# A change to a kernel

A Trainium2 kernel in raw Bass. Each change is traced through the code before it is run; then its result is given, and at the end why.

## The inputs

From the reference program:

~~~python
D_MODEL = 1024
BATCH = 1
SEQ = 1024
DEPTH = 1
MEM_LEN = 256
MIX_WIDTH = D_MODEL
GDN_HEADS = 4
GDN_HEAD_DIM = 128
GDN_WIDTH = GDN_HEADS * GDN_HEAD_DIM
CFM_WIDTH = MIX_WIDTH - GDN_WIDTH
GDN_SHORT_CONV = 4
CHUNK = 64
CFM_KERNEL = 31
XATTN_HEADS = 4
XATTN_HEAD_DIM = D_MODEL // XATTN_HEADS
D_FF = 2816
FFN_CONV = 3
EPS = 1e-6
IN_COLS = 4 * GDN_WIDTH + 2 * GDN_HEADS + 2 * CFM_WIDTH
HG_HEADS = 8
HG_DK = 128
HG_DV = D_MODEL // HG_HEADS
HG_CHUNK = 64
RET_HEADS = 8
RET_DV = D_MODEL // RET_HEADS
RET_DK = RET_DV // 2
RET_CHUNK = 128
ROPE_BASE = 10000.0
HG_Q = HG_HEADS * HG_DK
HG_V = HG_HEADS * HG_DV
RET_Q = RET_HEADS * RET_DK
RET_V = RET_HEADS * RET_DV
SPLITS = [HG_Q, HG_Q, HG_V, HG_V, RET_Q, RET_Q, RET_V, RET_V, D_MODEL, D_MODEL]
D_IN = sum(SPLITS)
_drawn_inputs = setup_inputs
def setup_inputs(seed=0):
    out = dict(first_inputs(seed))
    for name, value in second_inputs(seed + 1).items():
        if name != "x":
            out[name + "_2"] = value
    return out
def setup_inputs(seed=0):
    import zlib
    import numpy as np
    out = dict(_drawn_inputs(seed))
    spreads = {}
    factors = {'cfm_ln_b': 4.79,
     'ffn_conv_b': 4.028,
     'norm_g_2': 7.528,
     'b_ada_2': 7.663,
     'hg_lb_logits_2': 8.0,
     'hg_norm_g_2': 8.0,
     'ret_norm_g_2': 8.0}
    for name, (base, spread) in spreads.items():
        noise = np.random.default_rng([zlib.crc32(name.encode()), seed]).standard_normal(out[name].shape)
        drawn = base * np.exp(spread * noise) if base else spread * noise
        out[name] = __import__('jax').numpy.asarray(drawn.astype(out[name].dtype))
    for name, factor in factors.items():
        out[name] = (out[name] * factor).astype(out[name].dtype)
    return out
~~~

## The kernel

This version passes the check below. Parts that the changes do not touch are left out, as marked.

~~~python
from contextlib import ExitStack
import numpy as np
import concourse.bass as bass
from concourse import mybir
F32 = mybir.dt.float32
F32R = mybir.dt.float32r
I32 = mybir.dt.int32
ACT = mybir.ActivationFunctionType
ALU = mybir.AluOpType
AX_X = mybir.AxisListType.X
P = 128
D = 1024
T = 1024
NT = T // P
NK = D // P
MEM = 256
NM = MEM // P
STRIP = 2048
SC = STRIP // NK
HALF = STRIP // 2
WC = 2 * SC
EPS = 1e-6
GH, GD = 4, 128
GW = GH * GD
CW = D - GW
CT = CW // P
CTAPS = 31
# ... lines 28 to 33 left out
LEVELS = 7
HH = 8
RDK = 64
N_K, N_V = D // SC, D // SC
N_CFM = 2 * CW // SC
N_GATE = GW // WC
N_QKV = 3 * GW // SC
N_AB = 1
N_OUT = D // WC
N_Q = D // SC
N_FFN = 3 * FG
N_ADA = 3 * D // SC
N_HT = 2 * D // SC
# ... lines 47 to 62 stand in the diff
        _ring, _since = RINGS[_name], len(SLOT)
    for _ in range(_n):
        RAW_AT.append(sum(HALVES))
        HALVES.append(4 if _name in WIDE else 2)
        PART_AT.append(None if _name in UNSPLIT else len(SLOT))
        for _ in range(0 if _name in UNSPLIT else HALVES[-1]):
# ... lines 69 to 76 left out
    def __init__(self, sem, names, ahead=1, base=0):
        self.sem, self.names, self.n, self.ahead = sem, names.split(), len(names.split()), ahead
# ... lines 79 to 88 left out
def after(eng, steps, name, rnd, back=0):
    eng.wait_ge(steps.sem, steps.at(name, rnd) - back * steps.n)
# ... lines 91 to 93 left out
def build(nc, d, out):
    ctx = ExitStack()
    with ctx:
        base = (nc.sbuf_base + 63) // 64 * 64
        top = {"at": base}
        def place(name, shape, dt=F32, at=None):
            at = top if at is None else at
            size = int(np.prod(shape[1:])) * 4
            t = nc.alloc_sbuf_tensor_at(name, shape, dt, offset=at["at"])
            at["at"] += (size + 63) // 64 * 64
            return t
        def sem(name):
            return ctx.enter_context(nc.semaphore(name))
        def scratch(name, shape):
            return nc.dram_tensor(name, shape, F32, kind="Internal").ap()
        ident = place("ident", [P, P])
        ones = place("ones", [P, P])
        spare_at = top["at"]
        upto = place("upto", [P, P])
        low_masks = place("low_masks", [P, LEVELS, P])
# ... lines 114 to 122 left out
        w_raw = place("w_raw", [P, STRIP])
        w_hi = [place(f"w_hi{s}", [P, HALF], F32R) for s in range(4)]
        w_lo = [place(f"w_lo{s}", [P, HALF], F32R) for s in range(4)]
        act_hi_at = top["at"]
        act_hi = place("act_hi", [P, NK, T], F32R)
        act_lo = place("act_lo", [P, NK, T], F32R)
        ab_at = top["at"]
        ab = place("ab", [P, NT, 2 * GH])
        ada_c = place("ada_c", [P, NK])
        kT_at = top["at"]
        kT = place("kT", [P, NK, MEM])
        v_rows = place("v_rows", [P, MEM // P, D])
# ... lines 135 to 141 left out
        pp = [ctx.enter_context(nc.psum_tensor(f"pp{i}", [P, 1024], F32)) for i in range(4)]
        def bank(b):
            return pp[b // 2][:, (b % 2) * 512:(b % 2) * 512 + 512]
# ... lines 145 to 147 left out
        hT_s = scratch("hT_s", [3, D, T])
        z_s = scratch("z_s", [T, ZW])
        mod_s = scratch("mod_s", [1, 3 * D])
        w_loaded = [sem(f"w_loaded{h}") for h in range(2)]
# ... lines 152 to 158 stand in the diff
        def full(t):
            return t[tuple(slice(None) for _ in t.shape)]
# ... lines 161 to 163 left out
        def mixed(x, l, pair=None):
            sz, whole = 1 << l, x[:, :, :]
            first, pairs = (0, 2) if pair is None else (pair, 1)
# ... lines 167 to 169 left out
        def halves_ready(j, n):
            return RAW_AT[j] + n + 2
        def weights_ready(pe, j):
            pe.wait_ge(w_ready, halves_ready(j, HALVES[j]))
# ... lines 174 to 187 left out
        def product_T(pe, j, mt, dst, n=T, frees=True, acts=None, cols=P):
            hn = min(n, 512)
            high, low = acts or (act_hi, act_lo)
# ... lines 191 to 203 left out
        def product_rows(pe, j, t, dst, n=WC, first=False, final=False, acts=None, ks=range(NK)):
            high, low = acts or (act_hi, act_lo)
            per = NK // HALVES[j]
            for k in ks:
                if first and k % per == 0:
                    pe.wait_ge(w_ready, halves_ready(j, k // per + 1))
                for a, w in ((high, w_hi), (high, w_lo), (low, w_hi)):
                    last = pe.matmul(dst, a[:, k, t * P:(t + 1) * P], columns(w, j, k, 0, n),
                                     start=(k == 0 and a is high and w is w_hi), stop=(k == NK - 1 and a is low))
                    if first and k == 0 and a is high and w is w_hi:
                        begin(last)
                if final and k % per == per - 1 and k < NK - 1:
                    release(last)
            return last
# ... lines 218 to 280 left out
            def load(self, act, t):
                s = t % self.slots
                act.dma_start(self.x[s][:, :], self.src[t * P:(t + 1) * P, :]).then_inc(norm_loaded[s], 16)
# ... lines 284 to 289 left out
            def first(self, act, t):
                F = self.F
                F.done(act.activation(self.sq[:, :], self.y[:, t, :], ACT.Square, accum_out=self.small[:, t, 0:1]), "ssy")
                after(act, F, "ssy", t)
                F.done(act.activation(self.small[:, t, 1:2], self.small[:, t, 0:1], ACT.Sqrt, bias=EPS, scale=1.0 / D), "rty")
# ... lines 295 to 311 left out
            def turn(self, pe, t):
                after(pe, self.N, self.unit(), t)
                prior(pe, self.L, "lo1", t - 2)
                for k in range(NK):
                    last = pe.transpose(bank(self.pairs(t)[k // 4])[:, (k % 4) * P:(k % 4 + 1) * P], self.xn[t % 2][:, k * P:(k + 1) * P], ident[:, :])
                self.T.done(last, "turned")
# ... lines 318 to 335 left out
                N.done(dve.scalar_tensor_tensor(xn, self.y[:, t, :], self.small[:, t, 5:6], self.gx[:, :], ALU.mult, ALU.mult), "xn")
# ... lines 337 to 339 left out
            def low(self, dve, t):
                for i in range(2):
                    after(dve, self.H, f"hi{i}", t)
                    self.L.done(dve.tensor_tensor(self.part(act_lo, t, i), self.turned(t, i), self.part(act_hi, t, i).bitcast(F32), ALU.subtract), f"lo{i}")
# ... lines 344 to 350 left out
        def product_half(pe, j, mt, dst, h, frees=False):
            for k in range(NK):
                for w, a in ((w_hi, act_hi), (w_hi, act_lo), (w_lo, act_hi)):
                    last = pe.matmul(dst, columns(w, j, k, mt * P, P), a[:, k, h * 512:(h + 1) * 512],
                                     start=(k == 0 and w is w_hi and a is act_hi), stop=(k == NK - 1 and w is w_lo))
                    if frees:
                        begin(last)
                        frees = False
            return last
        class ProductNorm(Stage):
            barrier = False
            HT = NT // 2
# ... lines 363 to 390 left out
            def act(self, act):
                R, HT = self.norm, self.HT
                R.load_gains(act)
                def keep(k):
                    half, s, i = k // (N_OUT * HT), k // HT % N_OUT, k % HT
                    after(act, self.made, "made", k)
                    self.kept.done(act.activation(self.y[:, half * HT + i, s * WC:(s + 1) * WC], bank(2 * (k % 4)), ACT.Copy), "kept")
# ... lines 398 to 448 left out
        class Queries(Stage):
# ... lines 450 to 466 left out
            def act(self, act):
                R = self.prev.norm
                def keep(j):
                    h, m = j // NK, j % NK
                    after(act, self.pes, "q", j)
                    if h == 0:
                        after(act, R.N, "xn", m)
                        R.stored(act, m)
                    self.acts.done(act.activation(self.qT[:, m, h * 512:(h + 1) * 512], bank(2 * (j % 4)), ACT.Copy), "kept")
# ... lines 476 to 481 left out
        def taps(dve, V, name, rnd, dst, src, w, n, bias=None):
            for j in range(n):
# ... lines 484 to 489 left out
                else:
                    after(dve, V, f"{name}{j - 1}", rnd)
# ... lines 492 to 601 stand in the diff
                    after(dve, A, f"rt{u}", 0)
                    V.done(dve.reciprocal(self.small[:, u, 2:3], self.small[:, u, 1:2]), f"r{u}")
# ... lines 604 to 621 stand in the diff
            def __init__(self):
                super().__init__("mixin")
# ... lines 624 to 637 left out
                self.made = sem("mixin_made")
                self.params, self.ada = sem("mixin_params"), sem("mixin_ada")
                self.an = Steps(sem("mixin_act"), names(["sig0", "src0", "sig1", "sig2", "src1", "sig3", "abt", "abr", "ab0", "ab1"] + [f"silu{r}" for r in range(5)] + ["src2"]
                                                        + [f"silu{r}" for r in range(5, 12)] + ["src3"] + [f"gate{h}" for h in range(self.GATES)]), 0)
                self.glus = Steps(sem("mixin_glu"), names(f"glu{c}" for c in range(CT)), 0)
                self.longs = Steps(sem("mixin_long"), names(f"tap{c}.{j}" for c in range(CT) for j in range(CTAPS)), 0)
                self.shorts = Steps(sem("mixin_short"), names(f"tap{r}.{j}" for r in range(12) for j in range(GTAPS)), 0)
                self.stored = [sem(f"mixin_stored{s}") for s in range(2)]
                self.gate_stored = [sem(f"mixin_gate_stored{s}") for s in range(2)]
            GATES = NT
            GATE_BANKS = (0, 1, 0, 1, 5, 0, 1, 5)
            AB = 2 * CT
            def dst(self, job):
                return pp[job % 3]
# ... lines 652 to 681 left out
            def act(self, act):
# ... lines 683 to 701 left out
                act.wait_ge(self.ada, 16)
                act.activation(ada_c[:, :], self.cc[:, :], ACT.Silu)
                act.wait_ge(self.made, self.AB + 1)
# ... lines 705 to 707 left out
                act.wait_ge(self.made, self.AB + 3)
                turned = self.dst(self.AB)[:, 0:NT * 4 * GH].rearrange("p (t back ab h) -> p t back ab h", t=NT, back=2, ab=2)
                for back in range(2):
                    half = slice(2 * back, 2 * back + 2)
                    A.done(act.activation(ab[:, :, :].rearrange("p t (ab h) -> p t ab h", ab=2)[:, :, :, half], turned[:, :, back, :, half], ACT.Copy), f"ab{back}")
                for r in range(12):
# ... lines 714 to 725 left out
                    if r == 8:
                        self.delta.first_exps(act)
                    if r == 11:
# ... lines 729 to 739 stand in the diff
                        if job >= 3:
                            after(pe, self.glus, f"glu{(job - 3) // 2}", 0)
                        weights_ready(pe, strip + k)
# ... lines 743 to 749 left out
                for r in range(12):
                    j, job = FIRST_STRIP["qkv"] + r // 2, self.rows_of(r)
# ... lines 752 to 812 left out
        def recip_sqrt_refine(dve, A, V, name, rnd, m, y, tmp, extra=1.0):
# ... lines 814 to 821 left out
        class DeltaRule(Stage):
            barrier = False
            def __init__(self, src):
# ... lines 825 to 828 left out
                self.ps = Steps(sem("gdn_p_pe"), "rows ss gb kk kq ct", 0)
# ... lines 830 to 835 left out
                self.oa = Steps(sem("gdn_o_act"), "nwT vn osq on_ln on_y hi", 0)
                self.ov = Steps(sem("gdn_o_dve"), "gg oss om " + recip_sqrt_steps("on") + " oy on og s0 s1 s2 s3 lo", 0)
                self.fs = Steps(sem("gdn_cfm_pe"), "sum sumsq", 0)
# ... lines 839 to 844 stand in the diff
                b = self.buf
                self.ln = src.ln
                self.at["at"] = src.kept + 64
# ... lines 848 to 861 left out
                high, low, late = {"at": act_hi_at + 4 * T * 4}, {"at": act_hi_at + (NK + 4) * T * 4}, {"at": late_at}
# ... lines 863 to 885 left out
                self.loaded, self.gate_loaded = [sem(f"gdn_qkv_loaded{s}") for s in range(2)], [sem(f"gdn_gate_loaded{s}") for s in range(2)]
# ... lines 887 to 893 left out
            def made(self, pe):
                after(pe, self.ov, "lo", NT - 1)
                pe.wait_ge(self.last_dve, 2)
            A_, B_, K_, V_, G_, O1, O2, F_ = range(8)
# ... lines 898 to 907 left out
            def mixed(self, x, l):
# ... lines 909 to 915 stand in the diff
            def by_pair(self, x):
                return x.rearrange("p t (a h) -> p t a h", a=2)
            def sums(self):
# ... lines 919 to 924 stand in the diff
                act.dma_start(self.gn[:, :], d["gdn_norm_g"].broadcast_to((P, GD))).then_inc(self.params, 16)
                act.dma_start(self.bc[:, :], d["ada_cols"]).then_inc(self.params, 16)
            def first_exps(self, act):
# ... lines 928 to 935 left out
                act.activation(sm[:, 2], ab[:, :, GH:2 * GH], ACT.Exp, scale=-1.0).then_inc(self.prep_act, 1)
# ... lines 937 to 962 left out
            def act(self, act):
                P_, I_, O_, F = self.pa, self.ia, self.oa, self.fa
                def load(t):
                    act.dma_start(self.qkv[t % 2][:, :, :], qkvT_s.rearrange("(m p) n -> p m n", p=P)[:, :, t * P:(t + 1) * P]).then_inc(self.loaded[t % 2], 16)
# ... lines 967 to 990 left out
                for r in range(-1, NT + 2):
# ... lines 992 to 1052 left out
                    if state:
                        after(act, self.os, "o", o)
                        O_.done(act.activation(self.osq[:, :, :], self.four(self.O2), ACT.Square), "osq")
                        if o == NT - 1:
# ... lines 1057 to 1062 stand in the diff
                        after(act, O_, "on_ln", o)
# ... lines 1064 to 1080 left out
                    if o == NT - 1:
                        act.wait_ge(self.ada_turned, 1)
                        act.activation(self.mr[:, :], bank(self.F_)[0:3 * NK, 0:P], ACT.Copy).then_inc(self.ada_turned, 1)
# ... lines 1084 to 1094 left out
            def pe(self, pe):
# ... lines 1096 to 1099 left out
                def sums():
# ... lines 1101 to 1103 left out
                    for a, part in enumerate((upto, self.down)):
# ... lines 1105 to 1115 stand in the diff
                        pe.wait_ge(w_loaded[half], (RAW_AT[strip] // 2 + 1) * 16)
                    for m in range(2):
                        for k in range(NK):
                            c = k * SC + m * P
                            last = pe.matmul(bank(self.K_)[:, m:m + 1], w_raw[:, c:c + P], ada_c[:, k:k + 1], start=(k == 0), stop=(k == NK - 1))
                            if m == 1 and k == NK // 2 - 1:
                                last.then_inc(w_ready, 1)
                    last.then_inc(w_ready, 1)
# ... lines 1124 to 1146 left out
                for r in range(-1, NT + 2):
                    p, i, o = r + 1, r, r - 1
                    prep, inv, state = p < NT, 0 <= i < NT, 0 <= o < NT
# ... lines 1150 to 1155 stand in the diff
                    if r == 0:
                        after(pe, self.src.an, f"gate{self.src.GATES - 1}", 0)
                    if prep:
                        pe.wait_ge(self.loaded[p % 2], 16 * (p // 2 + 1))
# ... lines 1160 to 1179 left out
                    if o == NT - 1:
                        pe.wait_ge(self.ada_kept, N_ADA + 1)
                        pe.transpose(bank(self.F_)[0:3 * NK, 0:P], self.mc[:, :], ident[:, :]).then_inc(self.ada_turned, 1)
                    if state:
                        after(pe, self.iv, "u6", o)
                        prior(pe, self.ov, "on", o - 1)
                        for h, dst in enumerate(self.heads(self.O2)):
                            last = pe.matmul(dst, self.kbeg[o % 2][:, h, :], self.U[o % 2][:, self.of(h), :], start=True, stop=True)
# ... lines 1188 to 1193 stand in the diff
                            last = pe.matmul(dst, self.gtb[:, h, :], (upto if h < 2 else self.down)[:, :], start=True, stop=True)
# ... lines 1195 to 1198 left out
                    if state:
                        after(pe, self.oa, "nwT", o)
                        prior(pe, self.ov, "lo", o - 1)
                        for h, dst in enumerate(self.heads(self.O1)):
                            pe.matmul(dst, self.U[o % 2][:, self.of(h), :], self.vb[o % 2][:, h, :], start=True, stop=False)
                            last = pe.matmul(dst, self.nwT[:, h, :], self.S[:, h, :], start=False, stop=True)
# ... lines 1205 to 1210 stand in the diff
                            last = pe.matmul(dst, q[:, GH + h, :], q[:, GH + h, :], start=True, stop=True)
                        PP.done(last, "kk")
# ... lines 1213 to 1218 stand in the diff
                            last = pe.matmul(dst, q[:, GH + h, :], q[:, h, :], start=True, stop=True)
                        PP.done(last, "kq")
# ... lines 1221 to 1226 stand in the diff
                            pe.matmul(dst, self.qeT[o % 2][:, h, :], self.S[:, h, :], start=True, stop=False)
                            last = pe.matmul(dst, self.at_[o % 2][:, h, :], self.vn[:, h, :], start=False, stop=True)
# ... lines 1229 to 1237 left out
                    if state and o < NT - 1:
                        for h, dst in enumerate(self.heads(self.O1)):
                            last = pe.matmul(dst, self.kdec[o % 3][:, h, :], self.vn[:, h, :], start=True, stop=True)
# ... lines 1241 to 1248 stand in the diff
                        y(i, 5)
                    if inv:
# ... lines 1251 to 1256 stand in the diff
                        self.fs.done(last, "sum")
# ... lines 1258 to 1275 left out
            def dve(self, dve):
# ... lines 1277 to 1281 left out
                def sums():
# ... lines 1283 to 1287 left out
                    step(dve, dve.tensor_scalar(self.neg[:, 0, :], upto[:, :], -1.0, 1e30, ALU.add, ALU.mult), wait=False)
# ... lines 1289 to 1307 left out
                        compact(i, l + 1)
# ... lines 1309 to 1315 stand in the diff
                        dve.wait_ge(self.ada_kept, N_ADA)
# ... lines 1317 to 1447 left out
                        F.done(dve.tensor_scalar(self.cr[0][:, :], bank(self.F_)[:, 256:512], 1.0 / CW, EPS, ALU.mult, ALU.add), "v_m")
# ... lines 1449 to 1699 left out
                def first(t):
                    after(act, self.sums, "sum", (FG - 2) * NT + t)
                    N_.first(act, t)
# ... lines 1703 to 1813 left out
            def load(self, act):
                act.dma_start(self.lb[:, 0:2, :], d["lb_cols"]).then_inc(self.loaded, 16)
# ... lines 1816 to 1818 left out
            def first(self, dve):
                lb = self.lb
                dve.wait_ge(self.loaded, 16)
                dve.tensor_tensor(lb[:, 4, :], lb[:, 0, :], lb[:, 1, :], ALU.max).then_inc(self.prep, 1)
                dve.wait_ge(self.prep, 1)
                dve.tensor_tensor(lb[:, 2:4, :], lb[:, 0:2, :], lb[:, 4:5, :].broadcast_to((P, 2, NK)), ALU.subtract).then_inc(self.prep, 1)
# ... lines 1825 to 1954 left out
            def dst(self, u):
                return bank(7 - u % 2)
# ... lines 1957 to 2019 left out
            def load(self, eng, t):
                s = t % 2
                for j in (2, 1, 0):
                    eng.dma_start(self.qkb[s][:, j, :, :], hT_s[j].rearrange("(h p) n -> p h n", p=P)[:, :, t * P:(t + 1) * P]).then_inc(self.loaded[s], 16)
# ... lines 2024 to 2225 left out
            def load(self, act, t):
                s, rows = t % 2, slice(t * P, (t + 1) * P)
                if t == 0:
                    self.units.landed(act, 6)
                act.dma_start(self.qk[s][:, :, :].rearrange("p h e -> p (h e)"), z_s[rows, Z_RQ:Z_RQ + D]).then_inc(self.loaded[s], 16)
                act.dma_start(self.v[s][:, :, :].rearrange("p h e -> p (h e)"), z_s[rows, Z_RV:Z_RV + D]).then_inc(self.loaded[s], 16)
# ... lines 2232 to 2383 left out
        class Closing(Stage):
            HT = NT // 2
# ... lines 2386 to 2417 left out
                def load(t):
                    s, r = t % 2, slice(t * P, (t + 1) * P)
                    act.dma_start(self.rz[s][:, :], z_s[r, Z_RZ:Z_RZ + D]).then_inc(self.loaded[s], 16)
                    if t < self.HT:
                        act.dma_start(self.gb[s][:, :], z_s[r, Z_GB:Z_GB + D]).then_inc(self.loaded[s], 16)
                    act.dma_start(self.on[s][:, :], ob_s[r, :]).then_inc(self.loaded[s], 16)
                    act.dma_start(self.m[s][:, :], ma_s[r, :]).then_inc(self.loaded[s], 16)
# ... lines 2425 to 2480 left out
                def turn(t):
                    after(pe, V, "m", t)
                    if t >= 2:
                        after(pe, V, "lo", t - 2)
                    for j in range(NK):
                        last = pe.transpose(pp[t % 2][:, j * P:(j + 1) * P], self.m[t % 2][:, j * P:(j + 1) * P], ident[:, :])
                    PE.done(last, "turn")
# ... lines 2488 to 2509 left out
            def dve(self, dve):
# ... lines 2511 to 2529 left out
                def low(t):
                    after(dve, A, "hi", t)
                    V.done(tt(act_lo[:, :, t * P:(t + 1) * P], pp[t % 2][:, :].rearrange("p (h e) -> p h e", h=NK),
                              act_hi[:, :, t * P:(t + 1) * P].bitcast(F32), ALU.subtract), "lo")
                def add(k, half, strip, t):
# ... lines 2535 to 2540 left out
                    if k % (N_OUT * self.HT) == 0:
                        dve.wait_ge(self.x_loaded[half], 16)
# ... lines 2543 to 2548 left out
                    self.ndve.done(dve.scalar_tensor_tensor(self.y[:, t, :], self.y[:, t, :], self.small[:, t, 2:3], self.gx[:, :], ALU.mult, ALU.mult), "xn")
# ... lines 2550 to 2567 left out
        ma_s, ob_s = scratch("ma_s", [T, D]), scratch("ob_s", [T, D])
# ... lines 2569 to 2577 stand in the diff
        Attention(xq)
        xo = ProductNorm("xo", FIRST_STRIP["o"], x_s, rows[4], rows[3])
        ffn = Ffn(START2, xo)
# ... lines 2581 to 2583 left out
        hg.barrier = False
# ... lines 2585 to 2588 left out
        def _(sp):
            for r in range(NHALVES):
# ... lines 2591 to 2594 left out
                sp.wait_ge(w_ready, r + 1)
                sp.dma_start(w_raw[:, h * HALF:(h + 1) * HALF], d["weights"][r]).then_inc(w_loaded[h], 16)
        @block.gpsimd
        def _(pool):
# ... lines 2599 to 2604 stand in the diff
                elif j == FIRST_STRIP["z"]:
                    after(pool, ffn.norm.L, "lo1", NT - 1)
                    ffn.norm.settled(pool)
                for i in range(HALVES[j]):
                    r, q = RAW_AT[j] + i, PART_AT[j] + i
                    h, s = r % 2, SLOT[q]
                    raw, hi, lo = w_raw[:, h * HALF:(h + 1) * HALF], w_hi[s][:, :], w_lo[s][:, :]
                    pool.wait_ge(w_loaded[h], (r // 2 + 1) * 16)
                    if USED_BEFORE[q]:
                        pool.wait_ge(w_used, USED_BEFORE[q])
                    pool.tensor_copy(hi, raw).then_inc(w_split, 1)
                    pool.wait_ge(w_split, q + 1)
                    pool.tensor_tensor(lo, raw, hi.bitcast(F32), ALU.subtract).then_inc(w_ready, 1)
        @block.tensor
        def _(pe):
            done = 0
            for st in stages:
                st.pe_first(pe)
                st.pe(pe)
                if st.barrier:
# ... lines 2625 to 2629 left out
        def _(act):
# ... lines 2631 to 2641 left out
        def _(dve):
# ... lines 2643 to 2650 left out
def shape_constants():
    f = np.float32
    i = np.arange(P)
    low = np.zeros((P, LEVELS, P), f)
# ... lines 2655 to 2669 left out
    for j in range(HH // 2):
        for half in range(2):
            rows = slice(half * RDK, (half + 1) * RDK)
# ... lines 2673 to 2681 left out
def weight_stream(w):
    def strips(m, c0, n, width=SC):
        for j in range(n):
            s = m[:, c0 + j * width:c0 + (j + 1) * width].reshape(NK, P, -1).transpose(1, 0, 2)
            o = np.zeros((P, NK, SC), np.float32)
            o[:, :, :s.shape[2]] = s
            yield from o.reshape(P, 2, HALF).transpose(1, 0, 2)
    def wide(m, c0, n):
        for j in range(n):
            s = m[:, c0 + j * WC:c0 + (j + 1) * WC].reshape(NK, P, WC).transpose(1, 0, 2)
            yield from s.reshape(P, 4, HALF).transpose(1, 0, 2)
# ... lines 2693 to 2702 stand in the diff
# ... lines 2703 to 2710 left out
    hq, hf, hi, hz, rq, rk, rv, rz, ga, gb = np.cumsum([0, D, D, D, D, 512, 512, D, D, D])
# ... lines 2712 to 2715 left out
    for half in range(2):
# ... lines 2717 to 2748 left out
~~~

## The check

Each version is built for the chip and then run in the instruction-level simulator with its race detector on. The run must end, and the outputs must be finite and agree with the reference within bounds. A version can fail by a data race, a semaphore race, a deadlock, NaN or inf, wrong values, a read of memory that it has not written, or a refusal by the build. The simulator fills memory that was never written with NaN and refuses most reads of bytes that still belong to an earlier tile.

## Change 1, to the kernel above

~~~diff
--- before.py
+++ after.py
@@ -47,16 +47,22 @@
 N_HI = D // WC
 N_Z = (512 + 512 + 5 * D) // WC
 N_GB = D // WC
-ORDER = [("k", N_K), ("v", N_V), ("cfm", N_CFM), ("ab", N_AB), ("qkv", N_QKV), ("gate", N_GATE), ("ada", N_ADA),
+ADA_JOBS = (0, 2, 2, 2, 2, 1, 1, 1, 1, 0, 0)
+MEM_STRIPS = [("k", j) for j in range(N_K)] + [("v", j) for j in range(N_V)]
+DURING_DELTA, _a = [], 0
+for _r, _n in enumerate(ADA_JOBS[1:]):
+    DURING_DELTA += [(f"mem{_r}", 1)] * (_r < len(MEM_STRIPS)) + [(f"ada{_j}", 1) for _j in range(_a, _a + _n)]
+    _a += _n
+ORDER = [("cfm", N_CFM), ("ab", N_AB), ("qkv", N_QKV), ("gate", N_GATE), *DURING_DELTA,
          ("out", 2 * N_OUT), ("q", 2 * N_Q), ("o", 2 * N_OUT), ("ffn", N_FFN), ("hf_hq", 2 * N_HT),
          ("z", N_HI + N_Z), ("gb_late", N_GB), ("out2", 2 * N_OUT)]
 WIDE = ("gate", "out", "o", "z", "gb_late", "out2")
-UNSPLIT = ("ada",)
+UNSPLIT = [name for name, _ in DURING_DELTA]
 FIRST_STRIP = {}
-RINGS = {"k": (0, 1, 2, 3), "out": (0, 1, 2, 3, 4, 5), "ffn": (0, 1, 2, 3), "z": (4, 5, 2, 3, 0, 1)}
+RINGS = {"cfm": (0, 1, 2, 3), "out": (0, 1, 2, 3, 4, 5), "ffn": (0, 1, 2, 3), "z": (4, 5, 2, 3, 0, 1)}
 HALVES, RAW_AT, PART_AT = [], [], []
 SLOT, USED_BEFORE = [], []
-_ring, _since, _held = RINGS["k"], 0, {}
+_ring, _since, _held = RINGS["cfm"], 0, {}
 for _name, _n in ORDER:
     FIRST_STRIP[_name] = len(HALVES)
     if _name in RINGS:
@@ -152,7 +158,7 @@
         w_split, w_ready, w_used = sem("w_split"), sem("w_ready"), sem("w_used")
         consts_loaded = sem("consts_loaded")
         pe_stage, act_stage, dve_stage = sem("pe_stage"), sem("act_stage"), sem("dve_stage")
-        CONSTS = [(ident, "c_ident"), (ones, "c_ones"), (upto, "c_upto"), (low_masks, "c_low")]
+        CONSTS = [(ones, "c_ones"), (upto, "c_upto"), (low_masks, "c_low")]
         LATE = [(up_masks, "c_up"), (ret_decay, "c_decay"), (ret_xi, "c_xi"), (ret_zeta, "c_zeta"), (ret_gc, "c_gc"),
                 (cos_t, "c_cos"), (sin_t, "c_sin")]
         late_loaded, mod_loaded = sem("late_loaded"), sem("mod_loaded")
@@ -492,110 +498,103 @@
                     ins = dve.scalar_tensor_tensor(dst[:, j:T], src[:, 0:T - j], w(k), dst[:, j:T], ALU.mult, ALU.add)
                 V.done(ins, f"{name}{j}")
         class Front(Stage):
+            barrier = False
             SLOTS = 4
             def __init__(self):
                 super().__init__("front")
                 b = self.buf
-                self.mh, self.ml = b("mh", [P, NK, MEM], F32R), b("ml", [P, NK, MEM], F32R)
-                self.rows = [b(f"mem{s}", [P, D]) for s in range(NM)] + [b(f"x{s}", [P, D]) for s in range(self.SLOTS)]
+                self.rows = [b(f"x{s}", [P, D]) for s in range(self.SLOTS)] + [b(f"mem{s}", [P, D]) for s in range(NM)]
                 self.xn = [b(f"xn{s}", [P, D]) for s in range(2)]
                 self.sq = b("sq", [P, D])
                 self.gx, self.gm = b("gx", [P, D]), b("gm", [P, D])
                 self.small = b("small", [P, NM + NT, 4])
+                self.turned_mem = place("front_turned_mem", [P, NK, MEM], F32, {"at": kT_at + 4 * NK * MEM})
                 self.loaded = [sem(f"front_loaded{s}") for s in range(NM + self.SLOTS)]
-                self.gains = [sem("front_gain_mem"), sem("front_gain_x")]
+                self.gains, self.unit_loaded = [sem("front_gain_x"), sem("front_gain_mem")], sem("front_unit_loaded")
                 names = " ".join
-                self.n = NM + NT
+                self.n = NT + NM
                 self.pn = Steps(sem("front_turned"), names(f"turned{u}" for u in range(self.n)), 0)
-                self.made, self.kept = sem("front_made"), sem("front_kept")
                 an = []
                 for u in range(self.n + 1):
                     an += [f"ss{u}", f"rt{u}"] * (u < self.n) + [f"hi{u - 1}"] * (u > 0)
                 self.an = Steps(sem("front_act"), names(an), 0)
                 vn = []
                 for u in range(self.n + 1):
-                    vn += [f"r{u}", f"xn{u}"] * (u < self.n) + [f"lo{u - 1}"] * (u > 0)
+                    vn += [f"r{u}", f"xn{u}"] * (u < self.n) + [f"lo{u - 1}"] * (0 < u <= NT)
                 self.vn = Steps(sem("front_dve"), names(vn), 0)
             def slot(self, u):
-                return u if u < NM else NM + (u - NM) % self.SLOTS
+                return u % self.SLOTS if u < NT else self.SLOTS + u - NT
             def row(self, u):
                 return self.rows[self.slot(u)][:, :]
             def target(self, high, u):
-                if u < NM:
-                    return (self.mh if high else self.ml)[:, :, u * P:(u + 1) * P]
-                return (act_hi if high else act_lo)[:, :, (u - NM) * P:(u - NM + 1) * P]
+                if u >= NT:
+                    return self.turned_mem[:, :, (u - NT) * P:(u - NT + 1) * P]
+                return (act_hi if high else act_lo)[:, :, u * P:(u + 1) * P]
             def turned(self, u):
-                return pp[u % 2][:, :].rearrange("p (k n) -> p k n", k=NK)
-            def dst(self, strip, m):
-                return bank(4 + (2 * strip + m) % 4)[:, 0:MEM]
+                return pp[2 + u % 2][:, :].rearrange("p (k n) -> p k n", k=NK)
             def act(self, act):
                 A, V, PE = self.an, self.vn, self.pn
                 def load(u):
-                    src = d["mem"][u * P:(u + 1) * P, :] if u < NM else d["x"][(u - NM) * P:(u - NM + 1) * P, :]
+                    src = d["x"][u * P:(u + 1) * P, :] if u < NT else d["mem"][(u - NT) * P:(u - NT + 1) * P, :]
                     act.dma_start(self.row(u), src).then_inc(self.loaded[self.slot(u)], 16)
                 load(0)
-                load(1)
-                act.dma_start(self.gm[:, :], rows[6]).then_inc(self.gains[0], 16)
+                act.dma_start(self.gx[:, :], rows[0]).then_inc(self.gains[0], 16)
+                act.dma_start(full(ident), d["c_ident"]).then_inc(self.unit_loaded, 16)
+                for u in range(1, self.SLOTS):
+                    load(u)
                 for t, name in CONSTS:
                     act.dma_start(full(t), d[name]).then_inc(consts_loaded, 16)
-                load(NM)
-                act.dma_start(self.gx[:, :], rows[0]).then_inc(self.gains[1], 16)
-                for u in range(NM + 1, NM + self.SLOTS):
-                    load(u)
+                act.dma_start(self.gm[:, :], rows[6]).then_inc(self.gains[1], 16)
+                load(NT)
+                load(NT + 1)
                 def squares(u):
-                    act.wait_ge(self.loaded[self.slot(u)], 16 * (1 if u < NM else (u - NM) // self.SLOTS + 1))
+                    act.wait_ge(self.loaded[self.slot(u)], 16 * (u // self.SLOTS + 1 if u < NT else 1))
                     A.done(act.activation(self.sq[:, :], self.row(u), ACT.Square, accum_out=self.small[:, u, 0:1]), f"ss{u}")
                     after(act, A, f"ss{u}", 0)
                     A.done(act.activation(self.small[:, u, 1:2], self.small[:, u, 0:1], ACT.Sqrt, bias=EPS, scale=1.0 / D), f"rt{u}")
                 def high(u):
                     after(act, PE, f"turned{u}", 0)
                     A.done(act.activation(self.target(True, u), self.turned(u), ACT.Copy), f"hi{u}")
-                    if u >= NM and u + self.SLOTS < self.n:
+                    if u + self.SLOTS < NT:
                         load(u + self.SLOTS)
-                def keep(strip):
-                    for m in range(2):
-                        act.wait_ge(self.made, strip * 2 + m + 1)
-                        if strip < N_K:
-                            o = kT[:, 2 * strip + m, :]
-                        else:
-                            o = v_rows[:, m, (strip - N_K) * SC:(strip - N_K + 1) * SC]
-                        act.activation(o, self.dst(strip, m), ACT.Copy).then_inc(self.kept, 1)
                 for u in range(self.n):
                     squares(u)
                     if u >= 1:
                         high(u - 1)
-                    if u >= 4:
-                        keep(u - 4)
                 high(self.n - 1)
-                keep(self.n - 4)
-                keep(self.n - 3)
             def pe(self, pe):
                 A, V, PE = self.an, self.vn, self.pn
                 def turn(u):
                     after(pe, V, f"xn{u}", 0)
-                    if u >= 2:
+                    if u >= NT + 2:
+                        after(pe, A, f"hi{u - 2}", 0)
+                    elif u >= 2:
                         after(pe, V, f"lo{u - 2}", 0)
                     for k in range(NK):
-                        last = pe.transpose(pp[u % 2][:, k * P:(k + 1) * P], self.xn[u % 2][:, k * P:(k + 1) * P], ident[:, :])
+                        last = pe.transpose(pp[2 + u % 2][:, k * P:(k + 1) * P], self.xn[u % 2][:, k * P:(k + 1) * P], ident[:, :])
                     PE.done(last, f"turned{u}")
-                def product(strip):
-                    j = FIRST_STRIP["k"] + strip
-                    weights_ready(pe, j)
-                    for m in range(2):
-                        if strip >= 2:
-                            pe.wait_ge(self.kept, 2 * (strip - 2) + m + 1)
-                        if strip < N_K:
-                            last = product_T(pe, j, m, self.dst(strip, m), n=MEM, frees=(m == 0), acts=(self.mh, self.ml))
-                        else:
-                            last = product_rows(pe, j, m, self.dst(strip, m), n=SC, first=(m == 0), acts=(self.mh, self.ml))
-                        last.then_inc(self.made, 1)
+                def first(k, h):
+                    j = FIRST_STRIP["cfm"] + k
+                    if h == 0:
+                        weights_ready(pe, j)
+                    return product_half(pe, j, 0, self.mixin.dst(k)[:, h * 512:(h + 1) * 512], h, frees=(k == 0 and h == 0))
+                pe.wait_ge(self.unit_loaded, 16)
+                for u in range(NT // 2):
+                    turn(u)
+                after(pe, V, f"lo{NT // 2 - 1}", 0)
+                first(0, 0)
+                turn(4)
+                turn(5)
+                first(1, 0)
+                turn(6)
+                turn(7)
+                after(pe, V, f"lo{NT - 1}", 0)
+                first(0, 1).then_inc(self.mixin.made, 1)
+                turn(NT)
+                turn(NT + 1)
+                first(1, 1).then_inc(self.mixin.made, 1)
                 pe.wait_ge(consts_loaded, 16 * len(CONSTS))
-                turn(0)
-                turn(1)
-                after(pe, V, "lo1", 0)
-                for u in range(NM, self.n):
-                    turn(u)
-                    product(u - NM)
+                after(pe, A, f"hi{self.n - 1}", 0)
             def dve(self, dve):
                 A, V, PE = self.an, self.vn, self.pn
                 def scale(u):
@@ -604,18 +603,17 @@
                     after(dve, V, f"r{u}", 0)
                     if u >= 2:
                         after(dve, PE, f"turned{u - 2}", 0)
-                    if u == 0 or u == NM:
-                        dve.wait_ge(self.gains[u // NM], 16)
-                    gain = self.gm if u < NM else self.gx
+                    if u == 0 or u == NT:
+                        dve.wait_ge(self.gains[u // NT], 16)
+                    gain = self.gx if u < NT else self.gm
                     V.done(dve.scalar_tensor_tensor(self.xn[u % 2][:, :], self.row(u), self.small[:, u, 2:3], gain[:, :], ALU.mult, ALU.mult), f"xn{u}")
                 def low(u):
                     after(dve, A, f"hi{u}", 0)
                     V.done(dve.tensor_tensor(self.target(False, u), self.turned(u), self.target(True, u).bitcast(F32), ALU.subtract), f"lo{u}")
                 for u in range(self.n):
                     scale(u)
-                    if u >= 1:
+                    if 1 <= u <= NT:
                         low(u - 1)
-                low(self.n - 1)
         BACKWARDS = (6, 7, 10, 11)
         class MixIn(Stage):
             barrier = False
@@ -729,11 +727,11 @@
                         source(3)
                 self.qkv_stored(act)
             def pe(self, pe):
-                job = 0
                 A = self.an
                 def done(last):
                     last.then_inc(self.made, 1)
-                for c in range(CT):
+                job = 2
+                for c in range(1, CT):
                     strip = FIRST_STRIP["cfm"] + 2 * (c // 2)
                     m = c % 2
                     for k in range(2):
@@ -839,6 +837,8 @@
                 self.fa = Steps(sem("gdn_cfm_act"), "sq v_ln v_y", 0)
                 self.fv = Steps(sem("gdn_cfm_dve"), "cent v_m v_a v_b v_c v_r n0 n1 n2 n3 a0 a1 a2 a3", 0)
                 self.ada_kept = sem("gdn_ada_kept")
+                self.moved = [place(f"gdn_mem{n}", [P, GH, T], F32, {"at": act_hi_at + 4 * n * NK * T}) for n in range(2)]
+                self.mem_moved, self.mem_kept = sem("gdn_mem_moved"), sem("gdn_mem_kept")
                 self.ada_stored, self.ada_turned = sem("gdn_ada_stored"), sem("gdn_ada_turned")
                 self.last_act, self.last_dve = sem("gdn_last_act"), sem("gdn_last_dve")
                 self.at["at"] = src.kept
@@ -909,7 +909,7 @@
                 return mixed(x, l).rearrange("p (h b) two n -> p h b two n", h=2)
             def heads(self, b):
                 return [bank(b)[:, h * P:(h + 1) * P] for h in range(GH)]
-            ADA = (0, 2, 2, 2, 2, 1, 1, 1, 1, 0, 0)
+            ADA = ADA_JOBS
             def ada_of(self, r):
                 first = sum(self.ADA[:r + 1])
                 return range(first, first + self.ADA[r + 1])
@@ -919,6 +919,38 @@
                 return bank(self.O1)[:, 0:32].rearrange("p (a t h) -> p t a h", a=2, t=NT)
             def totals(self):
                 return bank(self.O1)[:, 32:64].rearrange("p (t h) -> p t h", t=NT)
+            def mem_part(self, k, m=None):
+                x = self.moved[k // GH][:, k % GH, T - MEM:T]
+                return x if m is None else x[:, m * P:(m + 1) * P]
+            def mem_sums(self, m):
+                return bank(self.F_)[:, m * MEM:(m + 1) * MEM]
+            def move_mem(self, pool):
+                mem = self.front.turned_mem
+                pool.wait_ge(self.src.made, self.src.AB + 2 + 12 + self.src.GATES)
+                for n, part in enumerate(self.moved):
+                    pool.tensor_copy(part[:, :, T - MEM:T], mem[:, GH * n:GH * n + GH, :]).then_inc(self.mem_moved, 1)
+            def mem_product(self, pe, r, part):
+                m, half = part // 2, part % 2
+                strip, (kind, _) = FIRST_STRIP[f"mem{r}"], MEM_STRIPS[r]
+                if part == 0:
+                    if r == 0:
+                        pe.wait_ge(self.mem_moved, 2)
+                        weights_ready(pe, strip - 1)
+                    pe.wait_ge(self.mem_kept, 2 * r)
+                if m == 0:
+                    pe.wait_ge(w_loaded[half], (RAW_AT[strip] // 2 + 1) * 16)
+                for k in range(half * NK // 2, (half + 1) * NK // 2):
+                    w = w_raw[:, k * SC:(k + 1) * SC]
+                    lhs, rhs = (w[:, m * P:(m + 1) * P], self.mem_part(k)) if kind == "k" else (self.mem_part(k, m), w)
+                    last = pe.matmul(self.mem_sums(m), lhs, rhs, start=(k == 0), stop=(k == NK - 1))
+                if m:
+                    last.then_inc(w_ready, 1)
+            def keep_mem(self, act, r):
+                strip, (kind, j) = FIRST_STRIP[f"mem{r}"], MEM_STRIPS[r]
+                act.wait_ge(w_ready, halves_ready(strip, 2))
+                for m in range(2):
+                    o = kT[:, 2 * j + m, :] if kind == "k" else v_rows[:, m, j * SC:(j + 1) * SC]
+                    act.activation(o, self.mem_sums(m), ACT.Copy).then_inc(self.mem_kept, 1)
             def load_params(self, act):
                 act.dma_start(self.al[:, 0, :], d["gdn_dt_bias"].broadcast_to((P, GH))).then_inc(self.params, 16)
                 act.dma_start(self.al[:, 1, :], d["gdn_a_log"].broadcast_to((P, GH))).then_inc(self.params, 16)
@@ -1057,6 +1089,8 @@
                             act.preload_act_table_set("natural_log_exp_and_others")
                     if inv:
                         self.copy_y(act, i, 5)
+                    if 0 <= r < len(MEM_STRIPS):
+                        self.keep_mem(act, r)
                     if state:
                         after(act, self.ov, "on_m", o)
                         O_.done(act.activation(self.s4[:, 6, :], self.s4[:, 5, :], ACT.Ln), "on_ln")
@@ -1105,11 +1139,9 @@
                         pe.matmul(bank(self.O1)[:, a * 16:a * 16 + 16].rearrange("p (t h) -> p t h", t=NT), part[:, :], g[:, :, a, :], start=True, stop=True)
                     pe.matmul(bank(self.O1)[:, 32:64], ones[:, :], self.g[:, :, :].rearrange("p t h -> p (t h)"), start=True, stop=True).then_inc(self.prep_pe, 1)
                 def ada(j):
-                    strip = FIRST_STRIP["ada"] + j
+                    strip = FIRST_STRIP[f"ada{j}"]
                     if j:
                         pe.wait_ge(self.ada_kept, j)
-                    else:
-                        weights_ready(pe, strip - 1)
                     if prep:
                         after(pe, self.pv, "l3", p)
                     for half in range(2):
@@ -1150,6 +1182,9 @@
                     f, fq = r % 2, r // 2
                     jobs = list(self.ada_of(r))
                     q = self.qkv[p % 2]
+                    def mem(part):
+                        if 0 <= r < len(MEM_STRIPS):
+                            self.mem_product(pe, r, part)
                     gates(0, 1, 2, 3, 4, 5)
                     if p == 0:
                         sums()
@@ -1188,6 +1223,7 @@
                         O.done(last, "wT")
                     if inv:
                         dd(i, 1)
+                    mem(0)
                     if prep:
                         after(pe, self.pv, "n_m", p)
                         for h, dst in enumerate(self.heads(self.G_)):
@@ -1205,6 +1241,7 @@
                         O.done(last, "vnew")
                     if inv:
                         dd(i, 2)
+                    mem(1)
                     if prep:
                         after(pe, self.pv, "kdec", p)
                         for h, dst in enumerate(self.heads(self.K_)):
@@ -1213,6 +1250,9 @@
                         gates(8)
                     if inv:
                         y(i, 3)
+                    if 0 <= r - 1 < NT:
+                        after(pe, self.fv, "v_m" if f == 0 else "cent", (r - 1) // 2)
+                    mem(2)
                     if prep:
                         after(pe, self.pv, "vb", p)
                         for h, dst in enumerate(self.heads(self.V_)):
@@ -1221,6 +1261,7 @@
                         gates(9, 10)
                     if inv:
                         dd(i, 3)
+                    mem(3)
                     if state:
                         after(pe, self.oa, "vn", o)
                         for h, dst in enumerate(self.heads(self.O2)):
@@ -1241,8 +1282,6 @@
                         O.done(last, "ds")
                     if inv:
                         dd(i, 4)
-                    if 0 <= r - 1 < NT:
-                        after(pe, self.fv, "v_m" if f == 0 else "cent", (r - 1) // 2)
                     for j in jobs[:1]:
                         ada(j)
                     if inv:
@@ -1251,6 +1290,8 @@
                         dd(i, 5)
                     if r == 0:
                         after(pe, self.src.longs, f"tap{CT - 1}.{CTAPS - 1}", 0)
+                    if 0 <= r < len(MEM_STRIPS):
+                        pe.wait_ge(self.mem_kept, 2 * r + 2)
                     if f == 0 and 0 <= fq < 4:
                         for c in range(CT):
                             last = pe.matmul(bank(self.F_)[:, 256:512], ones[:, :], self.conv_part(c, fq), start=(c == 0), stop=(c == CT - 1))
@@ -1309,7 +1350,7 @@
                 def compact(i, l):
                     (IV if l > 1 else PV).done(dve.tensor_copy(natural(self.Tc[i % 2][:, :, :], l), mixed(self.Tm[i % 2], l)), f"x{l}")
                 def ada(j):
-                    dve.wait_ge(w_ready, halves_ready(FIRST_STRIP["ada"] + j, 2))
+                    dve.wait_ge(w_ready, halves_ready(FIRST_STRIP[f"ada{j}"], 2))
                     part = slice(2 * j, 2 * j + 2)
                     tt(self.mc[:, part], bank(self.K_)[:, 0:2], self.bc[:, part], ALU.add).then_inc(self.ada_kept, 1)
                     if j == N_ADA - 1:
@@ -2569,9 +2610,10 @@
         m_s = scratch("m_s", [T, D])
         rows = [d["norm_rows"][j].broadcast_to((P, D)) for j in range(9)]
         START1, START2 = arena, kT_at
-        Front()
+        front = Front()
         mixin = MixIn()
         delta = DeltaRule(mixin)
+        front.mixin, delta.front = mixin, front
         mix = ProductNorm("mix", FIRST_STRIP["out"], d["x"], rows[2], rows[1])
         delta.fill, mix.source = mix, delta
         xq = Queries(mix)
@@ -2599,6 +2641,7 @@
             pool.sem_inc(w_ready, 2)
             for j in SPLIT_STRIPS:
                 if j == FIRST_STRIP["out"]:
+                    delta.move_mem(pool)
                     pool.wait_ge(w_ready, halves_ready(j, 0))
                 elif j == FIRST_STRIP["out"] + 1:
                     pool.wait_ge(delta.last_dve, 2)
@@ -2693,10 +2736,14 @@
     w_in, w_in2 = w["w_in"][0], w["w_in_2"][0]
     qkv, gate, abl = w_in[:, 0:3 * GW], w_in[:, 3 * GW:4 * GW], w_in[:, 4 * GW:4 * GW + 2 * GH]
     a, b = w_in[:, 4 * GW + 2 * GH:4 * GW + 2 * GH + CW], w_in[:, 4 * GW + 2 * GH + CW:]
-    out = [*strips(w["xa_w_kv"][0], 0, N_K + N_V)]
+    out = []
     for j in range(N_CFM // 2):
         out += [*strips(a, j * SC, 1), *strips(b, j * SC, 1)]
-    out += [*strips(abl, 0, 1, width=2 * GH), *strips(qkv, 0, N_QKV), *wide(gate, 0, N_GATE), *strips(w["w_ada_2"][0], 0, N_ADA)]
+    out += [*strips(abl, 0, 1, width=2 * GH), *strips(qkv, 0, N_QKV), *wide(gate, 0, N_GATE)]
+    mem, ada = list(strips(w["xa_w_kv"][0], 0, N_K + N_V)), list(strips(w["w_ada_2"][0], 0, N_ADA))
+    for name, _ in DURING_DELTA:
+        j = int(name[3:])
+        out += (mem if name[:3] == "mem" else ada)[2 * j:2 * j + 2]
     for m in ("w_out", "xa_w_q", "xa_w_o"):
         for half in range(2):
             out += [*strips(w[m][0], 0, N_Q)] if m == "xa_w_q" else [*wide(w[m][0], 0, N_OUT)]
~~~

### Trace

1. Hunks in order.
- Header: `ORDER` drops k/v/ada, adds mem0..7 and ada0..11 singly; `UNSPLIT`, `RINGS` follow.
- `CONSTS` loses ident.
- `Front`: no barrier, x tiles before mem tiles, new `turned_mem`, turns in pp2/pp3, first cfm products in pp0/pp1.
- `MixIn.pe` starts at c=1, job 2.
- `DeltaRule`: `moved`, `mem_moved`, `mem_kept`; `move_mem` (pool), `mem_product` (PE, bank 7), `keep_mem` (ACT). The `v_m`/`cent` wait moves earlier.
- Ada naming, wiring, pool call, host weight order.

2. Stream. `ADA_JOBS[1:]` is 2,2,2,2,1,1,1,1,0,0, summing to 12 = N_ADA. The order is mem0, ada0, ada1, mem1, ... mem7, ada11. `ada_of(0)` gives 0,1 and `ada_of(7)` gives 11, matching. The host takes two halves per strip, `[2*j:2*j+2]`, under the same names. cfm, ab, qkv, gate keep their order on both sides.

3. Raw halves. Every strip has 2 or 4 halves, so `RAW_AT` is even and half i sits in w_raw half i % 2. SP loads r at `w_ready` r+1; consuming half r brings it to r+3. In `mem_product`, parts 0,1 (m=0) read halves 0,1 without an increment; parts 2,3 read them again and each increments. Half 0 is thus released after its last reader. `w_loaded[half]` target (RAW//2+1)*16 matches that load. Can PE increments mix with pool ones? At r=0 `weights_ready(pe, strip - 1)` waits for the last gate half, and pool waits `halves_ready(j, 0)` at "out". The printed ada jobs come after `mem(3)`, in stream order. The count holds.

4. Front, slots. x uses slots 0..3, mem 4,5. Tile 7 waits 32 on slot 3; tile 8 waits 16 on slot 4. `load(u + 4)` follows hi{u}, which follows turned{u}, hence xn{u}; the row is free. Ident has its own semaphore, awaited before turn(0).

5. Front, step lists. DVE runs scale(0), scale(1), low(0), ... scale(8), low(7), scale(9); `vn` names r, xn and then lo for u up to 8, the same. ACT's list still ends in hi9. Turn 8 writes pp2 after lo6, turn 9 pp3 after lo7; both lo waits cover the hi read before them. The `u >= NT + 2` branch never runs, since u stops at 9.

6. Circular wait in Front? first(0,0) needs lo3: scale(4), before low(3), needs turned2, already issued. first(0,1) needs lo7, which needs hi7 after squares(8), then turned7, issued. scale(8) needs turned6 and the mem gain. Nothing needed lies behind first(0,1). turn(9) needs xn9, which needs turned7. No cycle.

7. First products. Half 0 reads activation columns 0..511, written by hi/lo 0..3; half 1 columns 512..1023, after lo7. The targets are separate banks of pp0, pp1. `made` reaches 1, then 2, and MixIn continues at job 2. Job 2 uses pp2, read last by hi8; PE ends Front on hi9. Job 3 uses pp0 and waits glu0. Slot release: one `begin` for strip cfm0, none for cfm1 at m=0. Strip cfm1 is used again by c=1, and releasing cfm0 earlier would be wrong. MixIn's own release lines (743 to 749) are left out, so this closes only as far as printed.

8. No barrier: may MixIn overwrite Front's arena early? ACT's hi9 waits turned9, which implies xn9, low(7), both transposes and all row and gain loads; ss9 was awaited too. ACT's parameter DMAs come after that. DVE finishes with scale(9) while PE may still read xn; its printed MixIn work starts from glu, behind sig0 and `made`, whose second increment follows turn(9). MixIn's opening DVE lines are left out. PE waits for all three CONSTS before producing made 3.

9. `turned_mem`. It starts at kT_at + 8192 bytes, the end of kT (8*256*4), and fills 8192 bytes over v_rows. It is written by hi8, hi9. Pool reads it after `made` 8+2+12+8 = 30: eight cfm, two for ab and its turn, twelve qkv, eight gate, consistent with ACT's printed waits at AB+1 and AB+3 if qkv products interleave. ACT first writes v_rows for mem4, after PE's `mem_moved` wait. Closed.

10. `moved`. Part 0 covers act_hi k=0..3, part 1 act_lo k=0..3; the printed `high`/`low` allocators start at k=4. Columns 768..1023 are used. Are they overwritten by the delta output? The high part of tile 6, columns 768..895, is made at r=8, the trip after mem7. It derives from the `o` product, and that is issued after `mem(3)`. The Trainium skill's TensorE page says MATMULs start and complete in program order, so the reads are over. Tile 7 comes at r=9. Pool's write follows every projection. Closed.

11. Operand legality. Pool copies SBUF to SBUF. k: lhsT [128,128], rhs [128,256], output [128,256] into kT[:, 2j+m, :]. v: lhsT mem columns, rhs 256 weights into v_rows[:, m]. Both operands are F32, written by Pool and DMA.

12. Bank 7 accumulation. m=0 is completed by parts 0,1 before part 2's start. That start clears bits, not data (the Trainium skill's PSUM page), so columns 0..255 survive. ACT reads after both. PE waits `mem_kept` 2r+2 before the next sum in columns 256..511. No other printed write to bank 7 falls between.

13. Bank 7 against DVE. The sum issued at the end of r-1 is read by cent or v_m; the wait now stands before mem(2), but mem(0) and mem(1) write columns 0..255 earlier. The PSUM page says two engines on one bank and quadrant collide even at disjoint columns. Is there another order? Before mem(0) PE has run dd(i,1) of trip r, whose operand `Tc` DVE makes in trip r-1. If DVE makes `Tc` behind it, dd(i,1) of trip r implies it. The lines between are left out, so this stays a residual risk.

14. Does the earlier wait deadlock? It would if DVE did cent/v_m of r-1 behind a product issued after mem(2). The same position in the text argues it is done at the end of trip r-1. ACT's keep_mem needs mem(3) and, before it, copy_y 5 and `o`, all issued before PE waits 2r+2. For r=0 there is no state; y5 precedes the wait. At r=8 `mem` does nothing and the bank 7 transpose is unchanged.

15. Weighing. No printed line shows a fault. The riskiest new access is mem(0) on bank 7 beside the CFM read, closed through the dd(i,1) dependence; next is mem7's read of `moved`, closed by `o` being issued after mem(3). The forecast is that the version passes, with the hidden DVE order and slot releases as doubt.

Verdict before the run: it passes the check (chance of passing: 71 in 100).

### Result

The version failed with a data race.

~~~text
PsumBankConflict: PSUM bank conflict (core 0): PE WRITE(pp3) and the earlier DVE READ(pp3) both use PSUM bank 7, partitions 0-31, and nothing orders them: the earlier instruction is DVE instruction #244 and engine PE is only synchronized with DVE instructions through #229.
Prior Instruction I-18576 : DVE TensorScalarPtr wait:S[mixin_long]>=120 out=[dt.float32@mixin_conv_93_set+3099:[[4096, 128], [1, 997]]] in=[dt.float32@pp3_set:[[1024, 128], [1, 997]], dt.float32@mixin_cw_95_set+96:[[124, 128], [1, 1]], dt.float32@mixin_conv_93_set+3099:[[4096, 128], [1, 997]]] op0=AluOpType.mult reverse0=False op1=AluOpType.add reverse1=False apply_transpose=False is_tensor_scalar_addr=False is_scalar_tensor_tensor=True is_tensor_tensor_scan=False negate_second_output=False  update:S[mixin_long]++1
Current Instruction I-3617 :  PE Matmult wait:S[w_loaded0]>=224 out=[dt.float32@pp3_set+512:[[1024, 128], [1, 256]]] in=[dt.float32@gdn_mem0_112_set+768:[[4096, 128], [1, 256]], dt.float32@w_raw_60_set:[[2048, 128], [1, 128]]] start_tensor_calc=True stop_tensor_calc=False tile_size=(128, 128) tile_position=(0, 0) 
~~~

## Trying a fix

The message sets a PE matmul into bank 7, columns 0 to 255, against the DVE's tap 3.27, which still reads pp3, banks 6 and 7. The target 224 is 14 * 16, so `RAW_AT` is 26: `mem0`, part 0, at r = 0. PE is synchronized through DVE #229; the tap is #244. The wait on `tap{CT - 1}.{CTAPS - 1}` guarded the first CFM sum late in trip 0, and the new `mem(0)` overtakes it. A repair can put that wait before `mem(0)`; waiting before `mem(2)` would leave part 0 exposed. The same slip may recur from r = 1: `mem(0)` precedes the wait on `v_m` or `cent`, whose reads share bank 7 although their columns differ. Both waits move ahead of `mem(0)`.

~~~diff
--- before.py
+++ after.py
@@ -1224,4 +1224,8 @@
                     if inv:
                         dd(i, 1)
+                    if r == 0:
+                        after(pe, self.src.longs, f"tap{CT - 1}.{CTAPS - 1}", 0)
+                    if 0 <= r - 1 < NT:
+                        after(pe, self.fv, "v_m" if f == 0 else "cent", (r - 1) // 2)
                     mem(0)
                     if prep:
@@ -1251,6 +1255,4 @@
                     if inv:
                         y(i, 3)
-                    if 0 <= r - 1 < NT:
-                        after(pe, self.fv, "v_m" if f == 0 else "cent", (r - 1) // 2)
                     mem(2)
                     if prep:
@@ -1289,6 +1291,4 @@
                     if inv:
                         dd(i, 5)
-                    if r == 0:
-                        after(pe, self.src.longs, f"tap{CT - 1}.{CTAPS - 1}", 0)
                     if 0 <= r < len(MEM_STRIPS):
                         pe.wait_ge(self.mem_kept, 2 * r + 2)
~~~

Every tap and every CFM read of bank 7 then precedes the memory product that writes it, and no semaphore count changes. The new risk is a deadlock: the left-out DVE lines may place the last taps, `cent` or `v_m` behind work that needs PE products issued after `mem(0)`. Tap 3.27 lies only 15 DVE instructions past the last one PE has waited for, so the taps likely form one run. The later `moved` reads remain a smaller doubt. Chance of passing: 66 in 100.

The patched version passed the check.

The run confirms that with the patched lines the reported conflict is gone and the moved waits cause no deadlock; the patched version was not run on a chip. The early tap wait cures it. Moving `v_m`/`cent` goes beyond the message and guesses at left-out DVE lines. An overlap of those reads with `mem(0)` and `mem(1)` would itself be a bank conflict.

## Why change 1 failed

The rule that decides is on the Trainium skill's PSUM page: two engines may not use one bank in the same quadrant at once, even at disjoint columns. Before the change the tap wait stood ahead of the first printed bank 7 write of trip 0. On a chip an overlap would raise a collision error and give wrong reads. Even without overlap, later taps would read memory sums in columns 512..767.

The trace in hindsight. Step 12 is incomplete. It says of bank 7 "No other printed write to bank 7 falls between", which counts writers only and never asks who still reads the bank when the first new write comes. Step 13 looked for readers but took only `cent` and `v_m`, assuming that the CFM reads were the sole DVE use.

The printed context held a hint: `after(pe, self.src.longs, f"tap{CT - 1}.{CTAPS - 1}", 0)` stands after `mem(3)` and before the `bank(self.F_)[:, 256:512]` product. By its place alone that wait could serve only the product's input, `self.conv_part(c, fq)`; that the taps read bank 7 is shown by the message, since the lines that give them their source are left out. Step 14 handled the neighbouring `mem_kept` wait and did not mention this one. Step 15 rightly ranked `mem(0)` on bank 7 as the riskiest access, but it named only the CFM read beside it, which does not exist yet at r = 0, and its forecast of a pass was false.

Step 13's own doubt, columns 0..255 written before the `v_m`/`cent` wait, is not settled by the two runs shown: the failing run stopped at r = 0, and the patched version moves that wait ahead of those writes.

To carry over. When new matmuls into a PSUM bank are placed earlier in a trip, find every wait that guarded the bank's former first write, including first-trip waits for the previous stage's readers, and check that each read or write of the bank by another engine in the same quadrant, if it had to finish before that first write, is still ordered before the new writes, by the wait moved ahead or by some other order.
